# A change to a kernel

A Trainium2 kernel in raw Bass. Each change is traced through the code before it is run; then its result is given, and at the end why.

## The inputs

From the reference program:

~~~python
D_MODEL = 1024
BATCH = 1
SEQ = 256
DEPTH = 1
CTX_LEN = 256
GRID_W = 64
FOURIER_W = 512
FOURIER_GROUPS = 8
RWKV_W = D_MODEL - FOURIER_W
HEAD = 64
N_HEADS = RWKV_W // HEAD
N_DIR = 2
DECAY_RANK = 64
ICLR_RANK = 64
GATE_RANK = 128
D_FF = 2816
RWKV_PROJ_W = 3 * RWKV_W + N_DIR * DECAY_RANK + N_DIR * ICLR_RANK + GATE_RANK
PROJ_W = FOURIER_W + RWKV_PROJ_W
NORM_EPS = 1e-6
GN_EPS = 64e-5
KK_EPS = 1e-12
N_META = 16
Q_BLOCK = 128
EPS = 1e-6
A_HEADS = 8
A_HEAD_DIM = 64
A_QK_WIDTH = A_HEADS * 2 * A_HEAD_DIM
A_V_WIDTH = A_HEADS * 2 * A_HEAD_DIM
B_HEADS = 8
B_KV_HEADS = 2
B_GROUP = B_HEADS // B_KV_HEADS
B_HEAD_DIM = 128
B_Q_WIDTH = B_HEADS * B_HEAD_DIM
B_KV_WIDTH = B_KV_HEADS * B_HEAD_DIM
ROPE_THETA = 10000.0
SPLITS = (A_QK_WIDTH, A_QK_WIDTH, A_V_WIDTH, B_Q_WIDTH, B_KV_WIDTH, B_KV_WIDTH, D_MODEL, D_MODEL)
IN_WIDTH = sum(SPLITS)
N_EXPERTS = 16
EXPERT_FF = 512
CAPACITY_FACTOR = 2
_drawn_inputs = setup_inputs
def setup_inputs(seed=0):
    out = dict(first_inputs(seed))
    for name, value in second_inputs(seed + 1).items():
        if name != "x":
            out[name + "_2"] = value
    return out
def setup_inputs(seed=0):
    import zlib
    import numpy as np
    out = dict(_drawn_inputs(seed))
    spreads = {}
    factors = {'c_ctx': 2.788,
     'decay_w2': 8.0,
     'iclr_a2': 4.795,
     'k_k': 5.703,
     'k_a': 3.854,
     'gn_g': 5.808,
     'gn_b': 6.207,
     'fourier_g': 3.351,
     'ffn_conv_b': 4.426,
     'g_mix_2': 2.984,
     'lambda_q1_2': 8.0,
     'lambda_k1_2': 2.685,
     'g_subln_2': 4.588,
     'g_qnorm_2': 8.0,
     'g_knorm_2': 8.0,
     'g_ffn_2': 3.752}
    for name, (base, spread) in spreads.items():
        noise = np.random.default_rng([zlib.crc32(name.encode()), seed]).standard_normal(out[name].shape)
        drawn = base * np.exp(spread * noise) if base else spread * noise
        out[name] = jnp.asarray(drawn.astype(out[name].dtype))
    for name, factor in factors.items():
        out[name] = (out[name] * factor).astype(out[name].dtype)
    return out
~~~

## The kernel

This version passes the check below. Parts that the changes do not touch are left out, as marked.

~~~python
from contextlib import ExitStack
import math
import numpy as np
import concourse.bass as bass
from concourse import mybir
ALU = mybir.AluOpType
ACT = mybir.ActivationFunctionType
AX = mybir.AxisListType.X
F32 = mybir.dt.float32
P = 128
D = 1024
KD = D // P
TX = 256
TC = 256
TB = TX + TC
FW = 512
RW = 512
HEAD = 64
NJ = RW // P
# ... lines 20 to 24 left out
EPS = 1e-6
# ... lines 26 to 58 left out
def constant_tables():
    t = {}
    i = np.arange(P)
    t["ident"] = np.eye(P)
# ... lines 63 to 78 left out
    g = FW // 8
# ... lines 80 to 87 left out
    scale = 1.0 / math.sqrt(TX * g)
    for k in range(2):
        t[f"tok_cos{k}"] = np.cos(ang)[k * P:(k + 1) * P] * scale
        t[f"tok_sin{k}"] = -np.sin(ang)[k * P:(k + 1) * P] * scale
# ... lines 92 to 127 left out
PARAM_SIZES = [("ada_b", 48), ("norm1_g", 8), ("norm2_g", 8), ("conv", 36), ("w0", 8), ("a0", 8), ("k_k", 4),
               ("k_a", 4), ("r_k", 4), ("gn_g", 4), ("gn_b", 4), ("fourier_g", 4), ("ffn_conv", 9 * 44),
# ... lines 130 to 183 left out
def two_blocks(nc, dram, out):
    with ExitStack() as ctx:
# ... lines 186 to 188 left out
        def S(name):
            if name not in sems:
                sems[name] = ctx.enter_context(nc.semaphore(name))
            return sems[name]
        def bank(b):
            return ps[:, b, :]
# ... lines 195 to 212 left out
        def cst(name):
            a, n = CONST[name]
            return consts[:, a:a + n]
        def prm(name, i=0, n=1):
            return params[:, PARAM[name] + i:PARAM[name] + i + n]
        ident = cst("ident")
# ... lines 219 to 225 left out
        four = m1.take(NJ, TX)
# ... lines 227 to 261 left out
        B1, B2, B3, B4, Q, A2I = (ms.take(*pair) for _ in range(6))
# ... lines 263 to 265 left out
        W8, MTI, M2TI, M4TI = (ms.take(*pair) for _ in range(4))
# ... lines 267 to 273 left out
        root_f = m1.take(TX)
# ... lines 275 to 277 left out
        probe = m1.take(1)
        both_roots = Places(mem, m1_root, m1_root + 2 * TB)
        VS = [VS0, both_roots.take(2, 2, NJ, C)]
        LOW, HIGH = slice(0, 64), slice(64, 128)
        VALUES, STATE = (LOW, HIGH), (HIGH, LOW)
# ... lines 283 to 380 left out
        last_use[FIRST_IN] = ("proj", FIRST_CHUNKS)
        dense = {"proj": (W_IN, W_OUT), "wout": (W_OUT, W_UP), "up": (W_UP, W_DOWN), "proj2": (W_IN2, W_B),
                 "branch_b": (W_B, W_A), "branch_a": (W_A, W_OUT2), "wout2": (W_OUT2, W_END)}
        for name, (b0, b1) in dense.items():
            n = FIRST_CHUNKS if name == "proj" else 0
# ... lines 386 to 391 left out
        def load_block(sp, b, free=True):
            if b >= RING and free:
                sp.wait_ge(S(last_use[b - RING][0]), last_use[b - RING][1])
            n = block_rows(b) * block_columns(b)
            sp.dma_start(ring[b % RING][:, 0:n], dram["weights"][b, :, 0:n]).then_inc(use[b % RING], 16)
        def have_block(engine, b):
            engine.wait_ge(use[b % RING], 16 * (b // RING + 1))
        def block_view(b):
            n = block_rows(b) * block_columns(b)
            return ring[b % RING][:, 0:n].rearrange("p (k c) -> p k c", k=block_rows(b))
        def by_pair(b, width):
            return bank(b)[:, 0:NJ * width].rearrange("p (j c) -> p j c", j=NJ)
        block = ctx.enter_context(nc.Block())
        NORMS = {"norm1": (0, 0), "four": (1, 8), "norm2": (2, 12), "gmix": (3, 20), "final1": (4, 20),
                 "gffn": (5, 37), "last": (6, 45)}
        META_SQUARES, FINAL_SQUARES = 21, 21
        HEAD_NORMS = {"qk": 0, "oa": 10}
        ROUTED = {"sums": 1, "logits": 2, "H_turned": 3, "aff_turned": 5, "late_H_turned": 6, "places_turned": 4 + KD}
        def routed(name, i=0):
            return S("routed_by_tensor"), ROUTED[name] + i
        PREPARED = {"squares_added": 0, "early_mod": KD - 1, "early_coefs": KD, "late_coefs": KD - 1 + 2 * N_ADA}
        def prepared(name, n):
            return S("prepared"), PREPARED[name] + n
# ... lines 415 to 421 stand in the diff
        VECTOR_SINGLES = ("cond_cleared", "ka_rest", "mean_mixed")
        def vector_single(name):
            return S("vector_singles"), VECTOR_SINGLES.index(name) + 1
        def by_vector(name, i=0):
            return S("routed_by_vector"), BY_VECTOR[name] + i
        def norm_root(name):
            return S("norm_roots"), NORMS[name][0] + 1
        STEPS = TB // C
        READ_FROM = 4
        JOBS = {"prep_made": (("removalsT", "removals", "A2", "A2T", "A4", "Q1", "W8", "M", "MT", "M2", "M2T", "turned",
                               "M4T"),
                              ("removalsT", "removals", "A2", "A2T", "A4", "Q1", "keys_turned", "W8", "M", "MT", "M2",
                               "M2T", "X0", "turned", "M4T")),
                "prep_kept_by_scalar": (("removalsT_copied", "keys_kept", "A2_kept", "Q1_kept", "W8_kept", "M_kept",
                                         "X0_kept", "M2_kept", "reads_kept"),
                                        ("removalsT_copied", "A2_kept", "Q1_kept", "keys_kept", "W8_kept", "M_kept",
                                         "M2_kept", "X0_kept", "reads_kept")),
                "prep_kept_by_vector": (("AT_kept", "A_kept", "A2T_kept", "A4_kept", "MT_kept", "M2T_kept", "M4T_kept",
                                         "gram_kept"),
                                        ("AT_kept", "A_kept", "A2T_kept", "A4_kept", "GU_kept", "MT_kept", "M2T_kept",
                                         "M4T_kept", "gram_kept")),
                "prep_kept_by_pool": (("Q0_kept", "far_kept", "A2_raised", "MT_raised", "M2T_raised"),) * 2,
                "chain_made": (("X1", "X2", "X3", "spread0", "spread1", "state_made"),) * 2,
# ... lines 445 to 489 left out
        PROJ = [("wd", 0), ("ad", 0), ("gd", 0)] + [(n, i) for n in ("k", "v", "r", "four") for i in range(NJ)]
# ... lines 491 to 501 left out
        SIDE = 6
# ... lines 503 to 505 left out
        def _(sp):
# ... lines 507 to 519 left out
            def place_values(s):
                if s == 0:
                    sp.wait_ge(S("proj"), 19)
# ... lines 523 to 529 left out
                for d in range(2):
                    for hp, rows in ((0, LOW), (1, HIGH)):
                        sp.dma_start(VS[s % 2][VALUES[d], d, hp, :, :], VT[chunk_at(s, d) // C][rows, :, :])\
# ... lines 533 to 546 left out
            for b in range(W_OUT, W_END):
                if b == W_OUT:
                    sp.wait_ge(*turn("M2T", STEPS - 1))
                    sp.wait_ge(*turn("MT_raised", STEPS - 1))
# ... lines 551 to 580 left out
        def _(pe):
# ... lines 582 to 585 left out
            def norm_sum(name, sq, c, chunks, n, b):
                pe.wait_ge(S("norm_squares"), NORMS[name][1] + c + 1)
                last = mm(bank(b)[:, 0:n], cst("ones"), sq[:, c, 0:n], start=c == 0, stop=c == chunks - 1)
# ... lines 589 to 623 left out
            def turn_mod(n):
                pe.wait_ge(S("mod_rows_kept"), n + 1)
                for c in range(4):
                    i = 2 * n + c if c < 2 else 6 + 2 * n + c
                    last = mm(bank(6)[:, 2 * i:2 * i + 2], mod_rows[:, n % 2, c * P:(c + 1) * P], cst("pick"),
                              start=True, stop=True)
                last.then_inc(S("mod_turned"), 1)
            def first_projection(kc):
                pe.wait_ge(S("h_ready"), 2 * (kc + 1))
                for j in range(FIRST_CHUNKS):
# ... lines 634 to 636 left out
                    if kc == KD - 1:
                        last.then_inc(S("proj"), 1)
            pe.wait_ge(S("consts_in"), 16)
            pe.wait_ge(*prepared("squares_added", KD - 1))
            mm(bank(7), cst("ones"), squares[:, 0, :], start=True, stop=True).then_inc(S("norm_sums"), 1)
# ... lines 642 to 670 left out
            def key_sums(n):
                pe.wait_ge(*norm_root("norm1"))
                pe.wait_ge(*prepared("early_mod", 2 * N_ADA - 1))
                pe.wait_ge(S("lora_in"), 48)
                for j in (n, n + 1):
# ... lines 676 to 678 left out
                    mm(bank(6 + j % 2).rearrange("p (a t) -> p a t", a=2), cst("headones"), kk_sq[j % 2],
                       start=True, stop=True).then_inc(S("kk_sums"), 1)
            def turn_values():
# ... lines 682 to 684 left out
                for q in range(4):
                    for i in (2 * q, 2 * q + 1):
                        for j in range(NJ):
                            for hp in (slice(0, 64), slice(64, 128)):
                                at = (i % 2) * NJ * C + j * C
                                last = mm(bank(4 + q)[hp, at:at + C], v[hp, j, i * C:(i + 1) * C], ident[hp, hp],
                                          start=True, stop=True)
                    last.then_inc(S("values_turned"), 1)
            def channel_spectrum(n):
# ... lines 694 to 696 left out
                for q in range(2):
                    last = mm(bank(n % 2)[:, q * 256:q * 256 + 256], four[:, 2 * jj + q, t * P:(t + 1) * P],
                              consts[:, CONST["chan_cos"][0]:CONST["chan_cos"][0] + 2 * P], start=True, stop=True)
                last.then_inc(S("spectrum"), 1)
            def token_spectrum(j, t):
# ... lines 702 to 707 left out
                for part, table in ((0, "tok_cos%d"), (1, "tok_sin%d")):
                    last = mm(bank(SIDE)[:, 0:TX], spectrum[:, t, j, part * P:(part + 1) * P], cst(table % t),
# ... lines 710 to 723 left out
            def turn_late(i):
                pe.wait_ge(S("mod_rows_kept"), N_ADA + i + 1)
                for c in range(4):
                    last = mm(bank(7)[:, 2 * c:2 * c + 2], late_rows[:, c * P:(c + 1) * P], cst("pick"),
# ... lines 728 to 762 left out
            def squares_of_near(s):
# ... lines 764 to 766 left out
                product("A2", prep_bank(s, 0), B1, B2)
                product("A2T", prep_bank(s, 1), B2, B1)
# ... lines 769 to 792 left out
            def squares_of_far(s):
                waits(s, "M_kept", "MT_kept")
                if s < READ_FROM:
                    waits(s, "X0_kept")
                product("M2", prep_bank(s, 0), B1, B2)
                product("M2T", prep_bank(s, 1), B2, B1)
# ... lines 799 to 819 left out
            def third_factor(s):
                waits(s, "X2_kept", "MT_raised")
                solve(s, "X3", MTI, X0, crossed=False)
            def spread_solution(s, d):
                if d == 0:
                    waits(s, "X3_kept", "reads_kept", "gram_kept")
                elif s < STEPS - 1:
                    waits(s, "for_state0", "for_values0")
                width, b = width_of(s), spread_bank(s, d)
                parts = ((slice(0, P), C, 3 * C, 0, 2),) if width == 2 * C else ((LOW, C, 2 * C, 0, 1), (HIGH, 2 * C, 3 * C, 1, 2))
                for j in range(NJ):
                    o = [bank(b + hp)[:, j * width:(j + 1) * width] for hp in range(2)]
                    for to, k0, k1, g0, g1 in parts:
                        for hp, rows in ((0, LOW), (1, HIGH)):
                            mm(o[hp][to], KX[s % 2][rows, d, j, k0:k1], RX[s % 2][rows, d, j, columns_after(s)],
                               start=True, stop=False)
                    for to, k0, k1, g0, g1 in parts:
                        for hp, rows in ((0, LOW), (1, HIGH)):
                            last = mm(o[hp][to], GR[rows, j, 2 * d + g0:2 * d + g1, :].rearrange("p a c -> p (a c)"),
                                      XB[rows, d, j, columns(s)], start=False, stop=True)
                last.then_inc(turns_of("spread%d" % d), 1)
            def state(s):
                waits(s, "for_state0", "for_state1", "for_values0", "for_values1")
                if s == 0:
                    pe.wait_ge(S("state_cleared"), 2)
                else:
                    waits(s - 1, "state0", "state1")
# ... lines 847 to 853 stand in the diff
                        for d in range(2):
                            at = (r * NJ + j) * C
                            last = mm(bank(SIDE)[STATE[d], at:at + C], KF[:, d, r, j, FIRST], VS[s % 2][:, d, r, j, :],
                                      start=True, stop=True)
                last.then_inc(turns_of("state_made"), 1)
            def read_out(s):
                waits(s, "for_state1", "for_values1")
                waits(s - 1, "state0", "state1")
                pe.wait_ge(S("values_placed%d" % (s % 2)), 64 * (s // 2 + 1))
                for d in range(2):
                    for j in range(NJ):
                        for hp, rows in ((0, LOW), (1, HIGH)):
                            at = (d * NJ + j) * C
                            last = mm(bank(CHAIN)[rows, at:at + C], VS[s % 2][:, d, hp, j, :],
                                      KF[:, d, hp, j, SECOND], start=True, stop=True)
                last.then_inc(S("y_made"), 1)
            def bonus_sum(j):
                pe.wait_ge(S("bonus_terms"), j + 1)
                mm(bank(j // 2)[:, (j % 2) * TX:(j % 2 + 1) * TX], cst("headones"), t4[:, j, :],
                   start=True, stop=True).then_inc(S("mix_sums"), 1)
            def gate_sum(j):
                mm(bank(4 + j // 2)[:, (j % 2) * TX:(j % 2 + 1) * TX], gate_w[:, j * P:(j + 1) * P], gd,
                   start=True, stop=True).then_inc(S("mix_sums"), 1)
            def beside_projection(j):
# ... lines 878 to 888 left out
            dense_product("proj", None, None, done=FIRST_CHUNKS,
# ... lines 890 to 900 left out
            for i in range(1, STEPS + 1):
# ... lines 902 to 935 left out
                elif i == NJ + 1:
                    waits(i - 2, "state0", "state1")
                    norm_sums("four", squares_f, NJ, TX, SIDE)
# ... lines 939 to 963 left out
            for j in range(NJ):
                pe.wait_ge(S("y_squares"), j + 1)
                for half in range(2):
                    m = NJ * half + j
                    last = mm(bank(6)[0:16, 0:P], cst("head_rows")[:, 14 - 2 * m:30 - 2 * m],
# ... lines 969 to 981 left out
            def early_sum(sq, n, b):
                pe.wait_ge(S("sums_of_squares"), KD - 2)
                mm(bank(b)[:, 0:n], cst("ones"), sq[:, 0, :], start=True, stop=False)
            def last_sum(name, sq, n, b):
                pe.wait_ge(S("norm_squares"), NORMS[name][1] + KD)
                mm(bank(b)[:, 0:n], cst("ones"), sq[:, KD - 1, :], start=False, stop=True).then_inc(S("norm_sums"), 1)
            have_block(pe, W_OUT)
            for j in range(2):
                for kc in range(NJ):
                    mm(bank(j)[:, 0:TX], block_view(W_OUT)[:, kc, j * P:(j + 1) * P], four[:, kc, :],
                       start=kc == 0, stop=False)
            dense_product("wout", lambda kc: four[:, kc, :] if kc < NJ else rw[:, kc - NJ, :], TX,
# ... lines 994 to 1012 left out
            def meta_sums():
                pe.wait_ge(S("norm_squares"), META_SQUARES)
                pe.wait_ge(S("residual_added"), KD + 2)
                for c in range(KD):
                    mm(bank(5)[:, 0:META], cst("ones"), sq_meta[:, c, :], start=c == 0, stop=c == KD - 1)
            def final_sums(c):
# ... lines 1019 to 1022 left out
                one = mm(bank(4)[:, 0:TX], cst("ones"), sq2[:, c, :], start=c == 0, stop=c == KD - 1)
                two = mm(bank(5)[:, META:L], cst("ones"), sq_gained[:, c, :], start=c == 0, stop=c == KD - 1)
# ... lines 1025 to 1062 left out
            def rotate_heads(j):
                e = j - QK_NORM
                if 0 <= e < 10:
# ... lines 1066 to 1068 left out
                    mm(bank(4)[:, 0:L], cst("ones"), sqq[e % 2], start=True, stop=True).then_inc(S("head_sums"), 1)
# ... lines 1070 to 1079 left out
                if 0 <= e < 10:
# ... lines 1081 to 1084 left out
                    for t, (t0, nt) in enumerate(QC):
                        last = nc.tensor.transpose(bank(7)[0:nt, t * P:(t + 1) * P], src[:, t0:t0 + nt], ident)
# ... lines 1087 to 1133 left out
            def turn_weights(n):
                un = units[n]
                for m in range(un.maps):
# ... lines 1137 to 1142 left out
                    for t, (t0, nt) in enumerate(QC):
                        last = nc.tensor.transpose(bank(4 + w % 2)[0:nt, t * P:(t + 1) * P], ee[n % 3][:, m, t0:t0 + nt], ident)
# ... lines 1145 to 1169 left out
            def head_sum(e):
# ... lines 1171 to 1173 left out
                mm(bank(4)[:, 0:L], cst("ones"), sqq[e % 2], start=True, stop=True).then_inc(S("head_sums"), 1)
# ... lines 1175 to 1182 left out
            def router_sums(c):
                pe.wait_ge(S("norm_squares"), NORMS["gffn"][1] + c + 1)
                mm(bank(7)[0:RN, 0:L], router_pad[:, c, :], H[:, c, :], start=c == 0, stop=c == KD - 1)
                last = mm(bank(7)[SUMS:SUMS + RN, 0:L], cst("ones")[:, 0:RN], sqq8[:, c, :], start=c == 0, stop=c == KD - 1)
# ... lines 1187 to 1192 left out
            for t, (t0, nt) in enumerate(ROUTE):
                last = nc.tensor.transpose(bank(3)[0:nt, t * RN:(t + 1) * RN], raw[SUMS:SUMS + RN, t0:t0 + nt],
                                           ident[SUMS:SUMS + RN, SUMS:SUMS + RN])
            last.then_inc(routed("sums")[0], 1)
            pe.wait_ge(*by_vector("logits_kept"))
            for t, (t0, nt) in enumerate(ROUTE):
                last = nc.tensor.transpose(bank(0)[0:nt, t * RN:(t + 1) * RN], raw[0:RN, t0:t0 + nt], ident[0:RN, 0:RN])
            last.then_inc(routed("logits")[0], 1)
            for c in range(KD):
                if c >= 2:
                    pe.wait_ge(S("utok_kept"), c - 1)
                for t, (t0, nt) in enumerate(REAL):
                    last = nc.tensor.transpose(bank(1 + c % 2)[:, t * P:(t + 1) * P], H[:, c, t0:t0 + nt], ident)
                last.then_inc(routed("H_turned")[0], 1)
                if c == 1:
                    pe.wait_ge(*by_vector("aff"))
                    for t, (t0, nt) in enumerate(ROUTE):
                        last = nc.tensor.transpose(bank(3)[0:NE, t0:t0 + nt], aff[0:nt, t, :], ident[0:nt, 0:nt])
                    last.then_inc(routed("aff_turned")[0], 1)
            pe.wait_ge(*by_vector("places"))
            for t, (t0, nt) in enumerate(REAL):
                last = nc.tensor.transpose(bank(4)[:, t * NE:(t + 1) * NE], places[0:NE, t0:t0 + nt],
                                           ident[0:NE, 0:NE])
# ... lines 1216 to 1232 left out
            def turn_selection(i):
                if i >= 2:
                    pe.wait_ge(S("selT_kept"), i - 1)
                for t in range(2):
                    last = nc.tensor.transpose(bank(5 + i % 2)[:, t * P:(t + 1) * P],
                                               selA[:, t, 2 * i:2 * i + 2, :].rearrange("p e s -> p (e s)"), ident)
# ... lines 1239 to 1269 left out
            for i in range(NE // 2):
# ... lines 1271 to 1284 left out
                for f in range(4):
                    last = nc.tensor.transpose(bank(2)[:, f * P:(f + 1) * P], hid[:, f * P:(f + 1) * P], ident)
# ... lines 1287 to 1311 left out
        def _(act):
            A = nc.scalar.activation
            act.dma_start(params, dram["params"]).then_inc(S("params_in"), 16)
            def norm(name, src, sq, chunks, n, b, rt, eps, wait=None, width=D):
# ... lines 1316 to 1320 left out
                A(rt[:, 0:n], bank(b)[:, 0:n], ACT.Sqrt, scale=1.0 / width, bias=eps).then_inc(S("norm_roots"), 1)
# ... lines 1322 to 1325 left out
            norm("norm1", tokens, squares, KD, TB, 7, root, EPS)
            for n in range(N_ADA):
# ... lines 1328 to 1330 left out
                A(mod_rows[:, n % 2, :], bank(4 + n % 2), ACT.Copy).then_inc(S("mod_rows_kept"), 1)
                for c in (2 * n, 2 * n + 1):
                    for half in range(2):
                        act.wait_ge(S("h_scaled"), 2 * c + half + 1)
                        x = h[:, c, half * TC:(half + 1) * TC]
                        A(x, x, ACT.Identity, bias=mod[:, c, 1 - half:2 - half]).then_inc(S("h_ready"), 1)
            def decays(s, d):
# ... lines 1338 to 1343 left out
                A(EC[d], cum[:, d, :, t:t + C], ACT.Exp, scale=-LOG_DECAY)
                A(EI[:, d], cum[:, d, :, t:t + C], ACT.Exp, scale=LOG_DECAY).then_inc(S("decays"), 1)
            def keep(s, name, dst, src, scale=1.0):
                A(dst, src, ACT.Copy, scale=scale).then_inc(turns_of(name), 1)
# ... lines 1348 to 1372 left out
            def keep_turned(s):
# ... lines 1374 to 1378 left out
                A(GR[:, :, 1, :], made[:, 0, :, SECOND], ACT.Copy)
                A(GR[LOW, :, 2, :], made[HIGH, 1, :, FIRST], ACT.Copy)
# ... lines 1381 to 1384 left out
            def keep_factor(s, name, scale=1.0):
                act.wait_ge(*turn(name, s))
                keep(s, name + "_kept", XB[:, :, :, columns(s)], over_banks(CHAIN, width_of(s)), scale)
            def keep_spread(s, d):
                act.wait_ge(*turn("spread%d" % d, s))
                made = over_banks(spread_bank(s, d), width_of(s))
                keep(s, "for_state%d" % d, KF[STATE[d], d, :, :, columns(s)], made[STATE[d]])
            def keep_state(s):
                act.wait_ge(*turn("state_made", s))
                keep(s, "state0", VS[(s + 1) % 2][HIGH, 0].rearrange("p r j c -> p (r j c)"), bank(SIDE)[HIGH, :])
            def keep_read(s):
                act.wait_ge(S("y_made"), s - READ_FROM + 1)
                for d in range(2):
                    t = chunk_at(s, d) - TC
                    A(y[:, d, :, t:t + C],
                      bank(CHAIN)[:, d * NJ * C:(d + 1) * NJ * C].rearrange("p (j c) -> p j c", j=NJ), ACT.Copy)\
                        .then_inc(S("y_kept"), 1)
            def keep_mod(i):
                act.wait_ge(S("mod_turned"), i + (N_ADA + 1))
                A(mod[:, 4 * i + 16:4 * i + 20, :], bank(7)[:, 0:8].rearrange("p (n o) -> p n o", o=2), ACT.Copy)\
                    .then_inc(S("mod_kept"), 1)
            def key_factors():
                act.wait_ge(*vector_single("ka_rest"))
                act.wait_ge(S("lora_taken"), 16)
                for d in (1, 0):
                    for j in range(NJ):
                        if d == 0 and j == NJ - 1:
                            act.wait_ge(S("kk_unit"), NJ)
                        A(kd[1][:, j, :] if d == 1 else factors[j], iclr[:, d, j, :], ACT.Identity, scale=prm("k_a", j),
                          bias=ka_rest[:, j:j + 1]).then_inc(S("key_factors"), 1)
            def keep_late(i):
                act.wait_ge(S("mod_rows"), 2 * i + (N_ADA + 2))
                act.wait_ge(S("mod_turned"), N_ADA + i)
                A(late_rows, bank(7), ACT.Copy).then_inc(S("mod_rows_kept"), 1)
            def keep_lora(n):
                for m in (2 * n, 2 * n + 1):
# ... lines 1421 to 1423 left out
                    A(dst[:, d, j, :], bank(4 + d), ACT.Sigmoid, bias=prm(base, NJ * d + j))\
# ... lines 1425 to 1432 left out
            def root_keys(n):
                for j in (n, n + 1):
                    act.wait_ge(S("kk_sums"), j + 1)
                    A(kk_root[:, j, :], bank(6 + j % 2), ACT.Sqrt, bias=KK_EPS).then_inc(S("kk_root"), 1)
            def keep_spectrum(n):
                act.wait_ge(S("spectrum"), n + 1)
                t, jj = n // 2, n % 2
                A(spectrum[:, t, 2 * jj:2 * jj + 2, :], bank(n % 2).rearrange("p (q c) -> p q c", q=2), ACT.Copy)\
                    .then_inc(S("spectrum_kept"), 1)
            for j, (name, i) in enumerate(PROJ):
                act.wait_ge(S("proj"), j + 1)
                b = bank(j % 4)
                if name == "four":
                    A(four[:, i, :], b[:, 0:TX], ACT.Copy).then_inc(S("proj_taken"), 1)
                elif name == "wd":
                    A(wd, b, ACT.Tanh).then_inc(S("proj_taken"), 1)
                elif name == "ad":
                    A(ad, b, ACT.Copy).then_inc(S("proj_taken"), 1)
                elif name == "gd":
                    A(gd, b[:, 0:TX], ACT.Sigmoid).then_inc(S("proj_taken"), 1)
                else:
                    dst, q, n = {"r": (r, 0, TX), "k": (k, 4, TB), "v": (v, 8, TB)}[name]
                    A(dst[:, i, :], b[:, 0:n], ACT.Copy, scale=prm("conv", 12 + q + i)).then_inc(S("conv_mid"), 1)
# ... lines 1456 to 1467 left out
                if j == 11:
                    for q in range(4):
                        act.wait_ge(S("values_turned"), q + 1)
                        A(tokens[:, 2 * q:2 * q + 2, 0:TC], bank(4 + q).rearrange("p (i c) -> p i c", i=2), ACT.Copy)\
# ... lines 1472 to 1476 left out
                if j == 16:
                    keep_part_of_near(0)
                if j == 17:
                    keep_inverse(0)
                if j == 18:
                    keep_far(0)
            decays(1, 0)
            decays(1, 1)
            keep_spectrum(0)
            keep_spectrum(1)
            keep_far_square(0)
            keep_spectrum(2)
            keep_spectrum(3)
            keep_turned(0)
            def keep_mixed(j):
                act.wait_ge(S("mixed"), j + 1)
                A(four[:, j, :], bank(SIDE)[:, 0:TX], ACT.Copy).then_inc(S("mixed_kept"), 1)
            for i in range(1, STEPS + 1):
                if i >= 2:
                    keep_state(i - 2)
                if i < STEPS:
                    keep_removalsT(i)
                if i >= 2:
# ... lines 1500 to 1506 stand in the diff
                    decays(i + 1, 0)
                keep_factor(i - 1, "X3", -1.0)
                if i < STEPS:
                    keep_part_of_near(i)
                if NJ < i < STEPS:
                    keep_inverse(i)
                if i == NJ + 1:
                    act.wait_ge(S("mixed_kept"), NJ)
                    for c in range(NJ):
                        A(squares_f[:, c, :], four[:, c, :], ACT.Square).then_inc(S("norm_squares"), 1)
                keep_spread(i - 1, 0)
                if i <= NJ:
                    keep_inverse(i)
                    keep_mixed(i - 1)
                if i < STEPS:
                    keep_far(i)
                if i + 1 < STEPS:
# ... lines 1524 to 1530 stand in the diff
                if i - 1 < READ_FROM or i == STEPS:
                    keep_late(i - 1)
                if READ_FROM <= i - 1 < STEPS - 2:
                    keep_read(i - 1)
                if i < STEPS:
                    keep_turned(i)
                if READ_FROM < i < STEPS:
                    keep_late(i - 1)
            for j in range(NJ):
                act.wait_ge(*mix_sums("centred", j // 2 * 2 + 2))
                A(ysq[:, j, :], four_chunks(2)[:, j, :], ACT.Square).then_inc(S("y_squares"), 1)
            keep_mod(STEPS - 1)
            act.wait_ge(*mix_sums("var", 1))
            A(y[0:16, 1, 0, 0:P], bank(6)[0:16, 0:P], ACT.Sqrt, scale=1.0 / HEAD, bias=GN_EPS).then_inc(S("scalar_singles"), 1)
            for j in range(NJ):
                A(y[:, 0, j, :], four_chunks(2)[:, j, :], ACT.Copy, scale=prm("gn_g", j)).then_inc(S("y_centred"), 1)
            norm("norm2", xres, sq2, KD, TX, 7, root, EPS, wait=lambda c: act.wait_ge(S("residual_added"), c + 1))
            def middle_tap(j):
                if j < RAW_UP:
                    act.wait_ge(S("raw_taken"), 3 * (j + 1))
                else:
                    act.wait_ge(S("up"), j + 1)
                if j >= NG + 2:
                    act.wait_ge(S("ffn_mul"), j - NG - 1)
                dst = g[:, j, :] if j < NG else acc[:, j % 2, :]
                A(dst, bank(j % 4)[:, 0:TX], ACT.Identity, scale=prm("ffn_conv", 4 * 2 * NG + j),
                  bias=prm("ffn_b", j)).then_inc(S("ffn_mid"), 1)
            for c in range(KD):
                act.wait_ge(S("h2_scaled"), c + 1)
                A(h2[:, c, :], h2[:, c, :], ACT.Identity, bias=mod[:, 24 + c, 0:1]).then_inc(S("h2_ready"), 1)
# ... lines 1561 to 1573 left out
            for c in range(KD):
                act.wait_ge(S("residual_added"), KD + c + 1)
                A(sq2[:, c, :], xres[:, c, :], ACT.Square).then_inc(S("norm_squares"), 1)
                A(sq_gained[:, c, :], xres[:, c, :], ACT.Square, scale=prm("final_g", c)).then_inc(S("norm_squares"), 1)
            act.wait_ge(*vector_single("mean_mixed"))
            A(rt2[:, 0:META], mean2[:, 0:META], ACT.Sqrt, scale=1.0 / D, bias=EPS)
            A(rt2[:, META:L], mean2[:, META:L], ACT.Sqrt, scale=1.0 / D, bias=EPS * EPS).then_inc(S("norm_roots"), 1)
            A(root[:, 0:TX], bank(4)[:, 0:TX], ACT.Sqrt, scale=1.0 / D, bias=EPS).then_inc(S("norm_roots"), 1)
# ... lines 1582 to 1585 left out
            def head_root(name, e, width=P):
# ... lines 1587 to 1589 left out
                A(rt2, bank(4)[:, 0:L], ACT.Sqrt, scale=1.0 / width, bias=EPS).then_inc(S("head_roots"), 1)
            act.wait_ge(S("lam_sums"), 2)
            for j in range(RAW_IN, 36):
# ... lines 1593 to 1601 left out
                A(dst, bank(j % 4)[:, 0:L], ACT.Copy).then_inc(S("proj2_taken"), 1)
# ... lines 1603 to 1605 left out
            def exponentials(n):
# ... lines 1607 to 1611 left out
                scale = HEAD ** -0.5 if un.diff else P ** -0.5
                for m in range(2):
                    src = sc[n % 2][:, m, :] if un.diff else bank(2 * (n % 2) + m)[:, 0:L]
                    last = A(ee[n % 3][:, m, :], src, ACT.Exp, scale=scale, bias=stat[n % 3][:, 2 + m:3 + m],
                             accum_out=stat[n % 3][:, 4 + m:5 + m])
                last.then_inc(S("scores_read"), 1)
            def keep_weights(n):
# ... lines 1619 to 1622 left out
                for m in range(un.maps):
                    w = un.first_map + m
                    if un.tail:
# ... lines 1626 to 1628 left out
                        A(kept[:, 0:2], turned[:, 0:2, :, TAIL // 2:], ACT.Copy).then_inc(S("weights_kept"), 1)
                        A(kept[0:16, 2], turned[0:16, 2, :, TAIL // 2:], ACT.Copy).then_inc(S("weights_kept"), 1)
# ... lines 1631 to 1636 left out
                    A(buf[:, 0:2, q0:q0 + P], b[:, 0:2 * P].rearrange("p (t q) -> p t q", t=2), ACT.Copy)\
                        .then_inc(S("weights_kept"), 1)
                    A(buf[0:16, 2, q0:q0 + P], b[0:16, 2 * P:3 * P], ACT.Copy).then_inc(S("weights_kept"), 1)
            def keep_attended(n):
                un = units[n]
                for m in range(un.maps):
# ... lines 1643 to 1645 left out
                    A(dst, bank(attended_bank(hd))[:, 0:L], ACT.Copy).then_inc(S("attended_kept"), 1)
            def keep_gate(j):
                act.wait_ge(S("proj2"), 36 + j + 1)
                A(ga[:, j, :] if j < 8 else gb[:, j - 8, :], bank(gate_bank(j))[:, 0:L], ACT.Copy).then_inc(S("proj2_taken"), 1)
# ... lines 1650 to 1667 left out
            A(root_probe, prm("g_final", 0), ACT.Sqrt)
# ... lines 1669 to 1673 left out
            for rows, t0, t1 in parts:
                sums = bank(3)[0:rows, t0 * RN:t1 * RN].rearrange("p (t e) -> p t e", e=RN)[:, :, 0]
                last = A(token_root[0:rows, t0:t1], sums, ACT.Sqrt, scale=1.0 / D, bias=EPS)
            last.then_inc(S("norm_roots"), 1)
            A(exp_probe, prm("g_final", 0), ACT.Exp)
            act.wait_ge(S("logits_shifted"), 2)
            act.wait_ge(S("norm_recips"), NORMS["gffn"][0] + 1)
            for t, (t0, nt) in enumerate(ROUTE):
                last = A(aff[0:nt, t, :], logit[0:nt, t, :], ACT.Exp, scale=token_scale[0:nt, t:t + 1])
            last.then_inc(S("scalar_singles"), 1)
            for c in range(KD):
                act.wait_ge(*(routed("H_turned", c) if c < 2 else routed("late_H_turned", c - 2)))
                for t in range(2):
                    last = A(utok[:, t, c * P:(c + 1) * P], bank(1 + c % 2)[:, t * P:(t + 1) * P], ACT.Copy,
                             scale=token_scale[:, t:t + 1])
                last.then_inc(S("utok_kept"), 1)
            def keep_gathered(q, half):
                for g in range(2):
# ... lines 1692 to 1695 left out
                    A(xsT[q % 2][:, c], src[:, 0], ACT.Copy, scale=prm("g_ffn", c))
                    A(xsT[q % 2][:, c + 1], src[:, 1], ACT.Copy, scale=prm("g_ffn", c + 1))\
# ... lines 1698 to 1700 left out
            for i in range(NE // 2):
# ... lines 1702 to 1704 left out
                if i == 0:
                    for m in range(NE // 2):
                        act.wait_ge(S("selT"), m + 1)
                        A(selT[:, m, :], bank(5 + m % 2)[:, 0:TX], ACT.Copy).then_inc(S("selT_kept"), 1)
                act.wait_ge(S("hid_turned"), i + 1)
                A(hidT, bank(2).rearrange("p (f s) -> p f s", f=4), ACT.Copy).then_inc(S("hidT"), 1)
                if i < 6:
                    keep_gathered(i // 2 + 1, i % 2)
                for half in range(2):
                    act.wait_ge(S("down_e"), 2 * i + half + 1)
                    A(yexp[:, half * 512:(half + 1) * 512], bank(3 + half), ACT.Copy).then_inc(S("y_e"), 1)
            A(root_probe, prm("g_final", 0), ACT.Sqrt)
            norm("last", H[:, :, META:L], sqq8, KD, TX, 0, rt2, EPS,
                 wait=lambda c: act.wait_ge(S("added"), 4 * (NE // 2 - 1) + c // 2 + 1))
        @block.vector
        def _(dve):
            V_ = nc.vector
            tt, stt, ts = V_.tensor_tensor, V_.scalar_tensor_tensor, V_.tensor_scalar
            def apply_norm(name, src, dst, n, rt, rs, gain, done, chunks=KD):
                dve.wait_ge(*norm_root(name))
                V_.reciprocal(rs[:, 0:n], rt[:, 0:n]).then_inc(S("norm_recips"), 1)
                dve.wait_ge(S("norm_recips"), NORMS[name][0] + 1)
                for c in range(chunks):
                    stt(out=dst[:, c, :], in0=src[:, c, :], scalar=gain(c), in1=rs[:, 0:n], op0=ALU.mult,
                        op1=ALU.mult).then_inc(S(done), 1)
            V_.memset(cond_act, 0.0).then_inc(S("vector_singles"), 1)
            dve.wait_ge(S("params_in"), 16)
            tt(gain12, prm("final_g", 0, KD), prm("g_mix", 0, KD), ALU.mult)
            ts(ka_rest, prm("k_a", 0, NJ), -1.0, 1.0, ALU.mult, ALU.add).then_inc(S("vector_singles"), 1)
# ... lines 1734 to 1738 left out
            dve.wait_ge(*norm_root("norm1"))
# ... lines 1740 to 1742 left out
            early_b = bc(prm("ada_b", 0, 16).rearrange("p (a c o) -> p a c o", a=2, o=1), P, 2, KD, 2)
            norm1_g = per_channel(prm("norm1_g", 0, KD), KD, 2)
# ... lines 1745 to 1760 left out
            def conv(n):
# ... lines 1762 to 1767 left out
                stt(out=dst[:, :, 1:TX], in0=src[:, :, 0:TX - 1], scalar=prm("conv", q), in1=dst[:, :, 1:TX],
                    op0=ALU.mult, op1=ALU.add).then_inc(S("conv_steps"), 1)
                dve.wait_ge(S("conv_steps"), 2 * n + 1)
                stt(out=dst[:, :, 0:TX - 1], in0=src[:, :, 1:TX], scalar=prm("conv", 24 + q), in1=dst[:, :, 0:TX - 1],
                    op0=ALU.mult, op1=ALU.add).then_inc(S("conv_steps"), 1)
            def scaled_key(j):
                conv(j)
                dve.wait_ge(S("conv_steps"), 2 * j + 2)
                ts(kk[:, j, :], k[:, j, :], prm("k_k", j), None, ALU.mult).then_inc(S("kk_scaled"), 1)
# ... lines 1777 to 1783 left out
            def decay_sums(d):
                dve.wait_ge(S("lora_taken"), 7 + d)
                dve.wait_ge(S("lora_in"), 48)
                for j in range(NJ):
                    x, keep = cum[:, d, j, :], cst("keep%d" % d)
# ... lines 1789 to 1794 left out
            near = cst("near").rearrange("p (d o c) -> p d o c", d=2, o=1)
            grams = cst("gram").rearrange("p (d o c) -> p d o c", d=2, o=1)
            eye = bc(cst("eye").rearrange("p (d j c) -> p d j c", d=1, j=1), P, 2, NJ, C)
            def stage_reads(s):
                for d in range(2):
                    t = chunk_at(s, d)
                    if s >= 2:
                        dve.wait_ge(*turn("spread%d" % d, s - 2))
                    dve.wait_ge(*each_direction("decays", s, d))
                    tt(RX[s % 2][:, d, :, FIRST], kk[:, :, t:t + C], EP[d], ALU.mult).then_inc(S("reads_staged"), 1)
# ... lines 1805 to 1815 left out
            def keep_removals(s):
# ... lines 1817 to 1819 left out
                if s >= 1:
                    dve.wait_ge(*turn("MT_raised", s - 1))
                masked(B1, over_banks(prep_bank(s, 1), C), near[:, ::-1]).then_inc(turns_of("A_kept"), 1)
# ... lines 1823 to 1854 left out
            def keep_state(s):
                dve.wait_ge(*turn("state_made", s))
                V_.tensor_copy(VS[(s + 1) % 2][LOW, 1].rearrange("p r j c -> p (r j c)"), bank(SIDE)[LOW, :])\
# ... lines 1858 to 1873 left out
            dve.wait_ge(S("proj"), 11)
# ... lines 1875 to 1878 left out
            own(V_.memset(EX[0][:, :, 0:1], 1.0))
            own(V_.memset(EX[1][:, :, C:C + 1], 1.0))
            own.wait(dve)
            stage_reads(0)
            for n in range(8, 11):
                conv(n)
            for i in range(STEPS):
                if i >= 2:
                    keep_state(i - 2)
                keep_removals(i)
                if i == 0:
                    conv(11)
                if i >= 1:
                    dve.wait_ge(*turn("M2T_raised", i - 1))
                keep(i, "A2T", B4)
                if i >= 1:
                    keep_factor(i - 1)
                keep_raised(i, "A4", 0, B4)
                if i >= READ_FROM:
                    keep_keys(i)
                if i >= 1:
                    keep_spread(i - 1, 0)
                dve.wait_ge(*turn("Q0_kept", i))
# ... lines 1902 to 1908 stand in the diff
                    stage_own_reads(i + 1)
                if i == STEPS - 1:
# ... lines 1911 to 1923 stand in the diff
                    .then_inc(S("bonus_terms"), 1)
            n(tt(t4, kd[0][:, :, TC:TB], kd[1][:, :, TC:TB], ALU.add))
            stt(out=centring, in0=cst("headones"), scalar=-1.0 / HEAD, in1=ident, op0=ALU.mult, op1=ALU.add)
            keep_state(STEPS - 2)
            n.wait(dve)
            for j in range(3):
# ... lines 1930 to 1935 stand in the diff
            tt(bonus, four_chunks(0), v[:, :, TC:TB], ALU.mult).then_inc(S("y_sum"), 1)
            add_read(STEPS - 1)
            V_.tensor_copy(one_head, ident[0:16, 0:16].rearrange("p (a o) -> p a o", o=1).to_broadcast([16, 16, 64]))\
                .then_inc(S("y_sum"), 1)
            dve.wait_ge(S("mod_kept"), STEPS)
            tt(mod[:, 16:48, :], mod[:, 16:48, :], per_channel(prm("ada_b", 16, 32), 32, 2), ALU.add)\
                .then_inc(S("prepared"), 1)
            dve.wait_ge(*prepared("late_coefs", 1))
            stt(out=coef2, in0=mod[:, 32:40, 0], scalar=1.0, in1=prm("norm2_g", 0, KD), op0=ALU.add,
                op1=ALU.mult).then_inc(S("prepared"), 1)
            dve.wait_ge(*scalar_single("var_root"))
            V_.reciprocal(y[0:16, 1, 1, 0:P], y[0:16, 1, 0, 0:P]).then_inc(S("y_sum"), 1)
            def scale_head(j):
                dve.wait_ge(*mix_sums("factor", j // 2 * 2 + 2))
                dve.wait_ge(S("y_centred"), j + 1)
                tt(y[:, 0, j, :], four_chunks(6)[:, j, :], y[:, 0, j, :], ALU.mult).then_inc(S("y_scaled"), 1)
            def add_bonus(j):
                dve.wait_ge(S("y_scaled"), j + 1)
                n(stt(out=y[:, 0, j, :], in0=y[:, 0, j, :], scalar=prm("gn_b", j), in1=bonus[:, j, :], op0=ALU.add,
                      op1=ALU.add))
            def gated(j):
                tt(rw[:, j, :], four_chunks(4)[:, j, :], y[:, 0, j, :], ALU.mult).then_inc(S("rw_ready"), 1)
            dve.wait_ge(S("y_sum"), 1)
# ... lines 1959 to 1984 left out
            dve.wait_ge(*norm_root("norm2"))
# ... lines 1986 to 1996 left out
            for j in range(2 * NG):
# ... lines 1998 to 2000 left out
                for tap in range(9):
# ... lines 2002 to 2009 left out
                    n(stt(out=o, in0=src[:, r0 + dy:r1 + dy, c0 + dx:c1 + dx],
                          scalar=prm("ffn_conv", tap * 2 * NG + j), in1=o, op0=ALU.mult, op1=ALU.add))
# ... lines 2012 to 2014 left out
            tt(u_raw[:, :, 0:META], H[:, :, 0:META], per_channel(prm("g_mix", 0, KD), KD, META), ALU.mult)\
# ... lines 2016 to 2035 left out
            stt(out=mean2[:, META:L], in0=bank(4)[:, 0:TX], scalar=EPS, in1=mean2[:, META:L], op0=ALU.mult,
                op1=ALU.add).then_inc(S("vector_singles"), 1)
            dve.wait_ge(*norm_root("gmix"))
# ... lines 2039 to 2045 left out
            apply_norm("final1", xres, H[:, :, META:L], TX, root, rstd, lambda c: prm("final_g", c), "H_ready")
# ... lines 2047 to 2051 left out
            gain_made = own(ts(sub_gain, prm("subln"), 1.0 - LAM_INIT, None, ALU.mult))
# ... lines 2053 to 2062 left out
            for i in range(13):
                if i < 10:
                    normed_head("qk", i, qk(i), prm("qnorm") if i < 8 else prm("knorm"))
# ... lines 2066 to 2081 left out
            dve.wait_ge(*scalar_single("lam_exp"))
# ... lines 2083 to 2143 left out
            for c in range(KD):
                ts(router_pad[:, c, 0:NE], router[:, c, :], prm("g_ffn", c), None, ALU.mult)
# ... lines 2146 to 2164 left out
            dve.wait_ge(*norm_root("gffn"))
# ... lines 2166 to 2168 left out
            dve.wait_ge(*scalar_single("logits_exp"))
# ... lines 2170 to 2236 left out
            apply_norm("last", H[:, :, META:L], H[:, :, META:L], TX, rt2, rs2, lambda c: prm("g_final", c), "out_ready")
        @block.gpsimd
        def _(pool):
# ... lines 2240 to 2253 left out
            one_eye = cst("eye").rearrange("p (j c) -> p j c", j=1)
            eye = bc(cst("eye").rearrange("p (d j c) -> p d j c", d=1, j=1), P, 2, NJ, C)
            far = bc(cst("far").rearrange("p (d o c) -> p d o c", d=2, o=1), P, 2, NJ, C)
# ... lines 2257 to 2259 left out
            def stage_keys(s):
                for d in range(2):
                    t = chunk_at(s, d)
                    if s >= 2:
                        pool.wait_ge(*turn("spread%d" % d, s - 2))
                    keys, last_token = KX[s % 2][:, d], C - 1 if d == 0 else 0
                    pool.wait_ge(*each_direction("decays", s, d))
                    n(tt(keys[:, :, FIRST], iclr[:, d, :, t:t + C], EI[:, d], ALU.mult))
                    n(tt(keys[:, :, (SECOND, THIRD)[d]], kd[d][:, :, t:t + C], EI[:, d], ALU.mult))
                    n(tt(RX[s % 2][:, d, :, SECOND], bc(one_eye, P, NJ, C),
                         bc(EC[d][:, :, last_token:last_token + 1], P, NJ, C), ALU.mult))
            def raise_one(s, name, dst, src, ready):
                pool.wait_ge(*turn(ready, s))
                tt(dst, src, eye, ALU.add).then_inc(turns_of(name), 1)
            pool.wait_ge(S("proj"), 11)
            put_eyes(0)
            stage_keys(0)
            pool.wait_ge(S("proj"), 15)
            for i in range(STEPS):
                raise_one(i, "Q0_kept", Q, B1, "A_kept")
                pool.wait_ge(*turn("removalsT_copied", i))
                tt(WR[:, :, :, FIRST], AO, far, ALU.mult).then_inc(turns_of("far_kept"), 1)
                pool.wait_ge(*turn("far_kept", i))
# ... lines 2283 to 2292 stand in the diff
            for c in range(KD):
                tt(h2[:, c, :], h2_raw[:, c, 0:TX], rstd[:, 0:TX], ALU.mult).then_inc(S("h2_scaled"), 1)
            for j in range(NG):
                pool.wait_ge(S("ffn_act"), j + 1)
                pool.wait_ge(S("ffn_taps"), 8 * (NG + j + 1))
                tt(g[:, j, :], g[:, j, :], acc[:, (NG + j) % 2, :], ALU.mult).then_inc(S("ffn_mul"), 1)
            pool.wait_ge(S("up"), 2 * NG)
            pool.dma_start(H[:, :, 0:META], dram["meta"]).then_inc(S("block2_in"), 16)
            pool.wait_ge(*norm_root("gmix"))
            pool.dma_start(late, dram["consts2"]).then_inc(S("block2_in"), 16)
            pool.dma_start(lam4.rearrange("p a b -> p (a b)"), dram["lambdas"].to_broadcast([P, 256]))\
                .then_inc(S("block2_in"), 16)
            for hd in range(AH + BH):
                kept, i = tails[hd % AH // TAIL_HEADS], hd % TAIL_HEADS
                at = slice(L - TAIL // 2, L)
                pool.wait_ge(S("weights_kept"), 2 * tail_maps_until(hd))
                if hd >= 2:
                    pool.wait_ge(S("attended"), hd - 1)
                G.tensor_copy(WT[hd % 2][:, 0:2, at], kept[:, 0:2, i]).then_inc(S("tails_placed"), 1)
                G.tensor_copy(WT[hd % 2][0:16, 2, at], kept[0:16, 2, i]).then_inc(S("tails_placed"), 1)
            pool.wait_ge(S("branch_b"), 1)
            pool.dma_start(router, dram["router"]).then_inc(S("router_in"), 16)
            pool.wait_ge(*norm_root("gffn"))
# ... lines 2316 to 2330 left out
def laid_out(i):
# ... lines 2332 to 2334 left out
    params = {
        "ada_b": i["ada_b"][0], "norm1_g": i["norm1_g"][0], "norm2_g": i["norm2_g"][0], "conv": i["rwkv_conv_w"][0],
        "w0": i["decay_w0"][0], "a0": i["iclr_a0"][0], "k_k": i["k_k"][0], "k_a": i["k_a"][0], "r_k": i["r_k"][0],
        "gn_g": i["gn_g"][0], "gn_b": i["gn_b"][0], "fourier_g": i["fourier_g"][0], "ffn_conv": i["ffn_conv_w"][0],
# ... lines 2339 to 2384 left out
~~~

## The check

Each version is built for the chip and then run in the instruction-level simulator with its race detector on. The run must end, and the outputs must be finite and agree with the reference within bounds. A version can fail by a data race, a semaphore race, a deadlock, NaN or inf, wrong values, a read of memory that it has not written, or a refusal by the build. The simulator fills memory that was never written with NaN and refuses most reads of bytes that still belong to an earlier tile. The race detector takes semaphore waits and drains, with what follows from them, as order. Queue order serves between TensorE's matmuls and transposes, except in the row-tile case below; on another engine it does not order a compute instruction's write after an earlier compute instruction's read, whatever the distance. It also counts as data races, when nothing orders them, two engines on one PSUM bank and 32-partition quadrant, reads included; two matmuls from different row tiles of one tiling mode into one bank and quadrant; and two Pool instructions in which different Q7 cores both read or both write the same 16 partitions, the cores being counted from each operand's start partition. A wait on an engine's compute instruction covers its earlier compute instructions. Most reads of SBUF or PSUM bytes last written under another tensor's name are refused, padding included.

## Change 1, to the kernel above

~~~diff
--- before.py
+++ after.py
@@ -415,7 +415,7 @@
         MIX = {"bonus": 0, "far_gate": 4, "centred": 6, "var": 10, "near_gate": 11, "factor": 13}
         def mix_sums(name, n):
             return S("mix_sums"), MIX[name] + n
-        SCALAR_SINGLES = ("var_root", "lam_exp", "logits_exp")
+        SCALAR_SINGLES = ("four_mean", "var_root", "lam_exp", "logits_exp")
         def scalar_single(name):
             return S("scalar_singles"), SCALAR_SINGLES.index(name) + 1
         BY_VECTOR = {"sums_kept": 1, "logits_kept": 2, "aff": 3, "places": 4, "sel": 5, "selA": 7, "banks_cleared": 8}
@@ -847,7 +847,7 @@
                 if s < NJ:
                     pe.wait_ge(S("mixed_kept"), s + 1)
                 elif s == NJ:
-                    pe.wait_ge(*norm_root("four"))
+                    pe.wait_ge(*scalar_single("four_mean"))
                 pe.wait_ge(S("values_placed%d" % (s % 2)), 64 * (s // 2 + 1))
                 for r in range(2):
                     for j in range(NJ):
@@ -1500,7 +1500,8 @@
                     keep_mod(i - 2)
                 keep_factor(i - 1, "X1")
                 if i == STEPS:
-                    A(probe, cst("ident")[:, 0:1], ACT.Sqrt)
+                    act.wait_ge(*scalar_single("four_mean"))
+                    A(root_f, root_f, ACT.Sqrt, bias=EPS).then_inc(S("norm_roots"), 1)
                 if i < STEPS:
                     keep_square(i)
                 if i + 1 < STEPS:
@@ -1524,7 +1525,7 @@
                     decays(i + 1, 1)
                 if i == NJ + 1:
                     act.wait_ge(S("norm_sums"), NORMS["four"][0] + 1)
-                    A(root_f, bank(SIDE)[:, 0:TX], ACT.Sqrt, scale=1.0 / FW, bias=EPS).then_inc(S("norm_roots"), 1)
+                    A(root_f, bank(SIDE)[:, 0:TX], ACT.Copy, scale=1.0 / FW).then_inc(S("scalar_singles"), 1)
                 keep_spread(i - 1, 1)
                 if i < STEPS:
                     keep_far_square(i)
@@ -1902,7 +1903,13 @@
                 keep(i, "MT", B1)
                 if i >= 1:
                     keep_spread(i - 1, 1)
+                if i == 0:
+                    dve.wait_ge(S("proj"), 19)
+                    stage_reads(1)
                 keep(i, "M2T", B4)
+                if i == 0:
+                    for d in range(2):
+                        V_.memset(VS[0][STATE[d], d], 0.0).then_inc(S("state_cleared"), 1)
                 if 1 <= i < STEPS - 1:
                     stage_reads(i + 1)
                 if READ_FROM <= i + 1 < STEPS:
@@ -1911,13 +1918,6 @@
                     add_read(i - 1)
                 keep_raised(i, "M4T", 0, M4TI)
                 keep_grams(i)
-                if i == 0:
-                    dve.wait_ge(S("proj"), 19)
-                    for d in range(2):
-                        V_.memset(VS[0][STATE[d], d], 0.0).then_inc(S("state_cleared"), 1)
-                    stage_reads(1)
-                if i == NJ + 1:
-                    apply_norm("four", four, four, TX, root_f, root_f, lambda c: prm("fourier_g", c), "four_norm", NJ)
             n = own
             def bonus_term(j):
                 stt(out=t4[:, j, :], in0=t4[:, j, :], scalar=prm("r_k", j), in1=r[:, j, :], op0=ALU.mult, op1=ALU.mult)\
@@ -1930,6 +1930,7 @@
                 bonus_term(j)
             keep_factor(STEPS - 1)
             bonus_term(3)
+            apply_norm("four", four, four, TX, root_f, root_f, lambda c: prm("fourier_g", c), "four_norm", NJ)
             keep_spread(STEPS - 1, 0)
             keep_spread(STEPS - 1, 1)
             dve.wait_ge(*mix_sums("bonus", NJ))
@@ -2283,10 +2284,11 @@
                 raise_one(i, "A2_raised", A2I, B3, "A2_kept")
                 if 1 <= i < STEPS - 1:
                     stage_keys(i + 1)
-                raise_one(i, "MT_raised", MTI, B1, "MT_kept")
                 if i == 0:
                     pool.wait_ge(S("proj"), 19)
                     put_eyes(1)
+                raise_one(i, "MT_raised", MTI, B1, "MT_kept")
+                if i == 0:
                     stage_keys(1)
                 raise_one(i, "M2T_raised", M2TI, B4, "M2T_kept")
             pool.wait_ge(S("norm_recips"), NORMS["norm2"][0] + 1)
~~~

### Trace

1. The hunks in order.
- `SCALAR_SINGLES` gains "four_mean" at the front, so `scalar_singles` targets become four_mean 1, var_root 2, lam_exp 3, logits_exp 4.
- Tensor `state(NJ)` waits for four_mean instead of `norm_roots` 2.
- Scalar, i == STEPS: the probe Sqrt becomes a wait and an in-place Sqrt of `root_f`, incrementing `norm_roots`.
- Scalar, i == NJ+1: the Sqrt out of `bank(SIDE)` becomes a scaled Copy, incrementing `scalar_singles`.
- Vector, i == 0: `stage_reads(1)` moves before `keep(0,"M2T",B4)`, and the `VS[0]` clears move after it, both ahead of M4T and the grams.
- Vector: `apply_norm("four", ...)` moves from i == 5 to after `bonus_term(3)`.
- Pool, i == 0: the proj 19 wait and `put_eyes(1)` move before MT_raised.

2. Sizes. `bank(SIDE)[STATE[d], at:at + C]` with at = (r*NJ+j)*C covers a 512-column bank in 8 pieces, so C = 64 and STEPS = 512/64 = 8. NJ = 4.

3. Do the renumbered singles still match their increments? The scalar program increments at i = 5 (Copy, value 1), then on the `y[0:16, 1, 0, 0:P]` Sqrt (2, var_root), and later on the logits exponential (target 4). The lam_exp increment is in left-out lines, but it was already one place in this list. Every target is computed by name through `index(name) + 1`, so the shift is uniform.

4. Order of `norm_roots`. norm1 gives 1, the new Sqrt at i = 8 gives 2, and norm2 gives 3, matching `NORMS`. All are on ScalarE in program order. `norm_recips` gives norm1 1, four 2, norm2 3: the moved `apply_norm` is still ahead of norm2 on the vector side. Pool's wait for norm2's value 3 keeps its meaning.

5. Is `root_f` read too early by the in-place Sqrt? The Copy increments `scalar_singles` to 1, and `act.wait_ge(*scalar_single("four_mean"))` stands immediately before the Sqrt. The value is reached by that one increment only. The second increment comes after the Sqrt on the same engine, so the wait is unambiguous. Arithmetic: sqrt(sum/512 + EPS) either way, with the scale applied in the Copy and EPS in the Sqrt bias. The Copy is fp32 from PSUM to SBUF, legal on ScalarE.

6. Can `bank(SIDE)` be overwritten before the Copy reads it? Tensor `state(4)` writes the bank next. It now waits for `scalar_singles` 1, attached to the Copy that reads the bank. That Copy waits only for `norm_sums` 2, produced by the tensor `norm_sums("four", ...)` at i = 5. No cycle arises, and the collision is excluded. Other waits on `norm_root("four")` in left-out lines cannot be inspected.

7. Could the vector wait for `norm_roots` 2 close a cycle? The vector engine reaches it after `keep_factor(7)` and `bonus_term(3)`. On ScalarE the Sqrt follows `keep_state(6)`, `keep_mod(6)` and `keep_factor(7, "X1")`. X2 is produced from X1_kept, and the vector's `keep_factor(7)` keeps X2, so ScalarE has already passed X1 or is about to issue the Sqrt. Vector `keep_state(6)` (`keep_state(STEPS - 2)`) also lies ahead of the wait. `keep_mod(6)` needs the tensor's late turns, not any spread of step 7. The vector's spreads of step 7, now behind the norm, are needed only by later tensor work. No cycle.

8. What went with the norm's wait at i = 5? It ordered the vector engine after ScalarE's squares and SIDE read. In iterations 6 and 7 the vector waits on `turn("state_made", 4)` and later, which the tensor issued after waiting for four_mean. That order comes back through `state(4)`. Writers of `four` and `squares_f` on ScalarE are before the Copy, so `norm_roots` 2 covers them for the later in-place stt. `root_f` lives longer, from i = 5 past the loop. It has its own `m1.take(TX)`; `both_roots` starts at `m1_root` and is 2*TB long. Further overlays of this span would be in left-out lines.

9. Is `four` normalised before the output projection reads it? The printed matmuls `block_view(W_OUT)[:, kc, ...], four[:, kc, :]` have no wait of their own for `four` in the printed lines. They come after `read_out(7)`, which does `waits(s, "for_state1", "for_values1")`. Vector `keep_spread(STEPS - 1, 1)` supplies for_values1 of step 7 and stands after all four stt of the norm. A wait on it covers the earlier vector instructions. The missed-norm suspicion falls.

10. The norm on the vector engine: the reciprocal in place on `root_f` is followed by `norm_recips` 2 before the stt reads it. Its stt inputs are full-partition SBUF tensors plus a [P,1] parameter. These are the same operands as before, and the neighbours touch `t4` and the for_values halves.

11. Vector i = 0: does waiting for decays(1) before M2T block whoever makes decays(1)? ScalarE runs `decays(1, 0)` and `decays(1, 1)` after `keep_far(0)`, and before the spectra and `keep_far_square(0)`. `keep_far(0)` needs products before M2. The tensor's `squares_of_far(0)` waits for M_kept, MT_kept and X0_kept; MT_kept is issued by the vector before the new wait. M2T_kept is therefore not upstream of `keep_far(0)` on the printed order. Reaching proj 19 needs conv(11), MT and earlier vector results at most, since M2 is kept by ScalarE only after all projection chunks. The inner waits of `decays` are left out, but for step 1 their natural antecedents are the step 0 stagings, which precede. No cycle is shown.

12. Memory of the moved stagings. RX[1] FIRST is written after `dve.wait_ge(S("proj"), 19)`, kept in front. s = 1 has no spread to wait for, and `each_direction("decays", 1, d)` orders the EP read. Pool writes the SECOND part and the eyes, disjoint from FIRST. The `VS[0]` clears formerly followed grams(0); do they need that? SyncE's `place_values(0)` writes the other partition halves of the same `VS[0]` span after proj 19, with lines 523-529 left out. The clears keep proj 19 and now also follow decays(1). The tensor's first state waits for `state_cleared` 2. The first writes into the state halves, for s = 1, follow state(0), whose address is `VS[1]`, so no early result is wiped.

13. Vector turn order stays MT, M2T, M4T, gram: `reads_staged` and `state_cleared` are other semaphores, so `turn` counts are unchanged.

14. Pool i = 0: the order becomes A2_raised, proj 19, `put_eyes(1)`, MT_raised, `stage_keys(1)`, M2T_raised. Does anything before proj 19 need MT_raised(0)? Its printed users are `third_factor` (X3), the vector's `keep_removals(1)` and the SyncE wait for step 7. All are beyond the projection. `put_eyes(1)` still precedes `stage_keys(1)`, so the pool's own count is unchanged, and B1 is not rewritten until MT_raised(0) is met in `keep_removals(1)`.

15. Weighing. No fault is found on the printed lines. The riskiest new access is the in-place Sqrt and late reciprocal of `root_f` with the late rewrite of `four`. It is closed by the four_mean wait, by `norm_root("four")`, and by `read_out`'s wait on for_values1 ahead of the W_OUT matmuls. The remaining risk is an unseen overlay on `root_f` or `VS[0]`, or an unseen wait. The forecast is that the version passes.

Verdict before the run: it passes the check (chance of passing: 83 in 100).

### Result

The version passed the check. It also gave the right result on a Trainium2 chip.

## Why change 1 passed

A near version deadlocked:

~~~text
DeadlockException: Deadlock detected!
simulate(): machine quiescent with 14 timeline(s) still parked — deadlock:
  Core 0: PE waits for ACT, ACT waits for PE.
  Core 0: PE is stuck at I-3141 (EventSemaphore, just before kernel.py:856): norm_roots (Sem163) is 1 and must be >= 2. ACT I-7526 (Activation, kernel.py:1504) would add 1, but comes 51 instructions after I-7437, where ACT is stuck; 5 more instructions would add to it.
  Core 0: ACT is stuck at I-7437 (Activation, kernel.py:1347): chain_made (Sem117) is 29 and m
~~~

From that version to this one:

~~~diff
--- before.py
+++ after.py
@@ -848,5 +848,5 @@
                     pe.wait_ge(S("mixed_kept"), s + 1)
                 elif s == NJ:
-                    pe.wait_ge(*norm_root("four"))
+                    pe.wait_ge(*scalar_single("four_mean"))
                 pe.wait_ge(S("values_placed%d" % (s % 2)), 64 * (s // 2 + 1))
                 for r in range(2):
~~~

The riskiest place is `state(4)`. The Sqrt that raises `norm_roots` to 2 moved from i = 5 to i = 8 on ScalarE, while the tensor engine still needs `bank(SIDE)` to be read before it writes step 4's state there. `pe.wait_ge(*scalar_single("four_mean"))` asks only for the Copy at i = 5, the instruction that reads the bank. That Copy waits for `norm_sums` 2, which the tensor engine gives before `state(4)`.

The near version kept `norm_root("four")` at that spot. Its message has PE stuck with `norm_roots` at 1, needing 2, and the increment 51 instructions beyond the point where ACT is stuck. `chain_made` counts six jobs a step, so 29 = 4*6 + 5: `spread1` of step 4 is done and `state_made` of step 4, the 30th, is not. The message is cut before the value ACT needs. The likely wait is `keep_state(4)` at i = 6, which needs 30. ACT must pass it to reach the Sqrt at i = 8, and PE must pass the Sqrt's count to make the state.

The rule comes from the code and the message: a wait must not name an increment that sits on its engine behind a wait for this engine's own later work.

The trace in hindsight. The forecast was right. Step 6 decided it: `state(4)` now waits for the Copy, whose own wait is for `norm_sums` 2 and which stands on ScalarE at i = 5, ahead of `keep_state(4)`, so bank order is kept without a cycle. It did not say that the old wait would now deadlock, the point the near run shows. Step 7 rested partly on the left-out body of the vector's `keep_factor`, step 9 on the left-out place of `read_out(7)`, and step 11 on the left-out waits in `decays` and the far products. The pass settles, for the checker, the doubts in steps 6, 8 and 15 about other waits and overlays of `root_f` or `VS[0]`. The separate chip run gave right values.

To carry over. When an increment moves later on its engine, find every wait on that semaphore value and check that the engine can reach the new place without work that the waiter does afterwards. If the waiter only needs a PSUM bank to have been read, wait on the instruction that reads it.
